# A change to a kernel

A Trainium2 kernel in raw Bass. Each change is traced through the code before it is run; then its result is given, and at the end why.

## The inputs

From the reference program:

~~~python
D_MODEL = 2048
BATCH = 1
SEQ = 256
DEPTH = 1
CTX_LEN = 256
GRID_W = 64
EPS = 1e-6
F32 = jnp.float32
S5_WIDTH = D_MODEL // 2
S5_GROUP = 16
S5_GROUPS = S5_WIDTH // S5_GROUP
S5_STATE = 64
SCAN_CHUNK = 128
LRU_WIDTH = D_MODEL // 2
LRU_HEADS = 16
LRU_BLOCK = LRU_WIDTH // LRU_HEADS
LRU_C = 8.0
CONV_W = 4
CONV_PAD_LO = (CONV_W - 1) // 2
CONV_PAD_HI = CONV_W - 1 - CONV_PAD_LO
N_KEYS = 128
N_EXPERTS = N_KEYS * N_KEYS
PEER_HEADS = 8
PEER_TOPK = 16
PEER_DKEY = 256
PEER_HALF = PEER_DKEY // 2
TOKEN_BLOCK = 128
IN_WIDTH = S5_WIDTH + 2 * LRU_WIDTH + 2 * D_MODEL
kernel_name = 'hybrid_s5_rglru_peer_dit'
~~~

The reference program's inputs, by name, type and shape:

~~~text
x: float32 [1, 256, 2048]
c: float32 [1, 2048]
ctx: float32 [1, 256, 2048]
c_ctx: float32 [2048]
w_ada: float32 [1, 2048, 12288]
b_ada: float32 [1, 12288]
g_norm1: float32 [1, 2048]
w_in: float32 [1, 2048, 7168]
s5_a_re: float32 [1, 2, 64, 64]
s5_a_im: float32 [1, 2, 64, 64]
s5_log_dt: float32 [1, 2, 64]
s5_b_re: float32 [1, 2, 64, 64, 16]
s5_b_im: float32 [1, 2, 64, 64, 16]
s5_c_re: float32 [1, 2, 64, 16, 64]
s5_c_im: float32 [1, 2, 64, 16, 64]
s5_d: float32 [1, 1024]
s5_w_glu: float32 [1, 1024, 1024]
lru_conv_w: float32 [1, 4, 1024]
lru_conv_b: float32 [1, 1024]
lru_lambda: float32 [1, 2, 1024]
lru_w_r: float32 [1, 2, 16, 64, 64]
lru_b_r: float32 [1, 2, 1024]
lru_w_i: float32 [1, 2, 16, 64, 64]
lru_b_i: float32 [1, 2, 1024]
w_proj_a: float32 [1, 1024, 2048]
w_proj_b: float32 [1, 1024, 2048]
w_out: float32 [1, 2048, 2048]
g_norm2: float32 [1, 2048]
peer_w_query: float32 [1, 2048, 2048]
peer_sub_keys: float32 [1, 2, 128, 128]
peer_u: float32 [1, 16384, 2048]
peer_v: float32 [1, 16384, 2048]
g_final: float32 [2048]
~~~

## The kernel

This version passes the check below. Parts that the changes do not touch are left out, as marked.

~~~python
from contextlib import ExitStack
import numpy as np
import concourse.bass as bass
from concourse import mybir
F32 = mybir.dt.float32
U32 = mybir.dt.uint32
ALU = mybir.AluOpType
ACT = mybir.ActivationFunctionType
AX = mybir.AxisListType
P = 128
D = 2048
T = 256
KD = D // P
W = D // 2
KW = W // P
GRID_W = 64
ROWS = T // GRID_W
EPS = 1e-6
LRU_C = 8.0
CONV = 4
G, H, N, Q = 64, 16, 64, 8
NC = 2 * T // Q
NL = T // Q
GS = 4
NSTAGE = G // GS
NLAG = 2 * Q - 1
COLS = 256
FIRST_CHUNKS = (1, 0)
LATE_CHUNKS = (2, 3, 4, 5)
UK = 8
RING = 5
NKEYS, HEADS, TOPK = 128, 8, 16
NV, NDIAG = 5, 6
EARLY_HEADS = 5
# ... lines 35 to 37 left out
PI = float(np.nextafter(np.float32(np.pi), np.float32(0)))
MAGIC = 1.5 * 2 ** 23
LOWEST = -3.0e38
def build(nc, t):
    ctx = ExitStack()
    with ctx:
        def sb(name, shape, dt=F32, stack=ctx):
            return stack.enter_context(nc.sbuf_tensor(name, shape, dt))[(slice(None),) * len(shape)]
        def sem(name):
            return ctx.enter_context(nc.semaphore(name))
        gates_dram = nc.dram_tensor("gates_dram", (2 * KD, P, T), F32, kind="Internal").ap()
        mods_dram = nc.dram_tensor("mods_dram", (2, 6 * D), F32, kind="Internal").ap()
        u_dram = nc.dram_tensor("u_dram", (KW, P, Q, NC), F32, kind="Internal").ap()
        y_dram = nc.dram_tensor("y_dram", (Q, H, G, NL), F32, kind="Internal").ap()
        w_ring = sb("w_ring", [P, RING, UK, COLS])
        ident = sb("ident", [P, P])
        mT = sb("mT", [P, KD, T])
        w_in = t["w_in"].rearrange("a (k p) n -> a p k n", p=P)[0]
# ... lines 56 to 68 left out
        def plan(src, slot, freed):
            uses[slot] += 1
            units.append((src, slot, freed_by[slot], uses[slot]))
            freed_by[slot] = freed
            return len(units) - 1
        n_pairs, n_ada = [0], [0]
        def plan_ada(chunk, k, slot):
            n_ada[0] += 1
            return plan(t["w_ada"][0, k * P:(k + 1) * P, chunk * D:(chunk + 1) * D], slot, (ada_used, n_ada[0]))
        def first_half(w, c, slot):
            n_pairs[0] += 1
            return plan(w[:, 0:UK, c * COLS:(c + 1) * COLS], slot, (unit_done, n_pairs[0]))
        def second_half(w, c, slot, s, count):
            return plan(w[:, UK:KD, c * COLS:(c + 1) * COLS], slot, (s, count))
        ada_at = [plan_ada(c, k, (KD * i + k) % RING) for i, c in enumerate(FIRST_CHUNKS) for k in range(KD)]
        late = [(c, k) for c in LATE_CHUNKS for k in range(KD)]
        wide = [W // COLS + c for c in range(W // COLS)] + list(range(W // COLS))
        after_wide = [2 * W // COLS + c for c in range(W // COLS)] + [3 * W // COLS + s for s in range(NSTAGE)]
        pairs = wide + after_wide
        turn = (2, 0, 1)
        pair_at = [[0, 0] for _ in pairs]
        def plan_first(n, slot):
            pair_at[n][0] = first_half(w_in, pairs[n], slot)
        def plan_second(n, slot):
            pair_at[n][1] = second_half(w_in, pairs[n], slot, acc_full, 2 * n + 2)
# ... lines 94 to 103 left out
        def next_slot():
            n_slot[0] = (n_slot[0] + 1) % RING
            return (n_slot[0] + RING - 1) % RING
# ... lines 107 to 114 left out
        NFIN = D // COLS
# ... lines 116 to 123 left out
        def load_unit(eng, u):
            src, slot, freed, _ = units[u]
            if freed is not None:
                eng.wait_ge(freed[0], freed[1])
            dst = w_ring[:, slot]
            if len(src.shape) == 2:
                dst = row_view(dst)
            eng.dma_start(dst, src).then_inc(w_in_sem[slot], 16)
        def unit(pe, u):
            pe.wait_ge(w_in_sem[units[u][1]], 16 * units[u][3])
            return w_ring[:, units[u][1]]
        mixer(nc, t, ctx, sem, w_ring, ident, mT, units, load_unit, unit, (ada_at, pair_at, glu_at, fin_at),
              acc_full, acc_free, unit_done, ada_used, fin_full, fin_used, mods_dram, u_dram, y_dram, gates_dram)
        peer(nc, t, sem, w_ring, ident, mT, units, load_unit, unit, unit_done,
             out_full, out_used, q_full, q_used, mods_dram)
def row_view(slot):
    return slot.rearrange("p k n -> p (k n)")
def stepper(eng, s):
    count = {}
    def link(ins, signal=None):
        x = s if signal is None else signal
        count[id(x)] = count.get(id(x), 0) + 1
        ins.then_inc(x, 1)
        eng.wait_ge(x, count[id(x)])
    return link
def mixer(nc, t, ctx, sem, w_ring, ident, mT, units, load_unit, unit, places, acc_full, acc_free, unit_done,
          ada_used, fin_full, fin_used, mods_dram, u_dram, y_dram, gates_dram):
    ada_at, pair_at, glu_at, fin_at = places
    with ExitStack() as st:
        def sb(name, shape, dt=F32):
            return st.enter_context(nc.sbuf_tensor(name, shape, dt))[(slice(None),) * len(shape)]
        ps = st.enter_context(nc.psum_tensor("ps", [P, 8, 512], F32))[:, :, :]
# ... lines 156 to 173 left out
        U = nT[:, :, 0:T].rearrange("p k (g c) -> p k g c", g=GS)
# ... lines 175 to 188 left out
        big = sb("big", [P, 14656])
        xt = [big[:, i * D:(i + 1) * D] for i in range(4)]
        cnat = big[:, 4 * D:4 * D + 2 * KW * P].rearrange("p (r g n) -> p r g n", r=2, g=KW)
        anat = big[0:G, 4 * D + 2048:4 * D + 2048 + 256].rearrange("p (r n) -> p r n", r=2)
        dnat = big[0:G, 4 * D + 2304:4 * D + 2320]
        btmp = big[:, 4 * D + 2320:4 * D + 2320 + 2 * G * H].rearrange("p (r g h) -> p r g h", r=2, g=G)
        pw = big[:, 12560:12560 + 2 * 9 * G].rearrange("p (r g j) -> p r g j", r=2, g=G)
        o = [0]
        def take(n):
            o[0] += n
            return big[:, o[0] - n:o[0]]
        vraw = take(2 * 512).rearrange("p (b n) -> p b n", b=2)
        xc = take(4 * 512).rearrange("p (b n) -> p b n", b=4)
        rt = take(6 * 512).rearrange("p (b d n) -> p b d n", b=3, d=2)
        ig = take(6 * 512).rearrange("p (b d n) -> p b d n", b=3, d=2)
        ag = take(6 * 512).rearrange("p (b d n) -> p b d n", b=3, d=2)
        ltmp = take(2 * 512).rearrange("p (d n) -> p d n", d=2)
        o[0] = 0
        M = take(3 * 2 * GS * Q * H).rearrange("p (b r g n h) -> p b r g n h", b=3, r=2, g=GS, n=Q)
        Mt = take(GS * Q * H).rearrange("p (g n h) -> p g n h", g=GS, n=Q)
        PB = take(2 * GS * P).rearrange("p (r g s h) -> p r g s h", r=2, g=GS, s=Q)
        PBt = take(GS * P).rearrange("p (g s h) -> p g s h", g=GS, s=Q)
        PT = take(2 * 2 * GS * P).rearrange("p (b r g n) -> p b r g n", b=2, r=2, g=GS)
        kst = take(GS * NLAG * H).rearrange("p (g n h) -> p g n h", g=GS, n=NLAG)
        Tz = take(2 * GS * P).rearrange("p (b g n) -> p b g n", b=2, g=GS)
        rot = take(2 * 2 * GS * NC).rearrange("p (b x g c) -> p b x g c", b=2, x=2, g=GS)
        rtmp = take(GS * NC).rearrange("p (g c) -> p g c", g=GS)
        Ssb = take(2 * GS * NC).rearrange("p (r g c) -> p r g c", r=2, g=GS)
        Sr = take(2 * GS * NC).rearrange("p (r g c) -> p r g c", r=2, g=GS)
        St = take(2 * GS * NC).rearrange("p (r g c) -> p r g c", r=2, g=GS)
        Rt = take(2 * 2 * GS * NC).rearrange("p (b r g c) -> p b r g c", b=2, r=2, g=GS)
        Hs = take(2 * 2 * GS * NL).rearrange("p (b r g c) -> p b r g c", b=2, r=2, g=GS)
        ysb = take(2 * GS * NL).rearrange("p (b g c) -> p b g c", b=2, g=GS)
        assert o[0] <= 14656, o
        o[0] = 0
        z5 = mT[:, KW:KD, :].rearrange("p k (s c) -> p k s c", s=Q)
        sg = take(2 * T).rearrange("p (b n) -> p b n", b=2)
        ya = take(KW * T).rearrange("p (k n) -> p k n", k=KW)
        yb = take(KW * T).rearrange("p (k n) -> p k n", k=KW)
        sgate = take(2 * 2 * 512).rearrange("p (b x n) -> p b x n", b=2, x=2)
        mt2 = take(2 * 512).rearrange("p (x n) -> p x n", x=2)
        id0, id_ready = sem("id0"), sem("id_ready")
        x_in = [sem(f"x_in{i}") for i in range(4)]
        crow_in, rows_in, s5_in, b_in = sem("crow_in"), sem("rows_in"), sem("s5_in"), sem("b_in")
        bd_zero, bd_in = sem("bd_zero"), sem("bd_in")
        silu_sig, silu_done, tr_setup, cols_done = sem("silu_sig"), sem("silu_done"), sem("tr_setup"), sem("cols_done")
        tr_s5, s5cols = sem("tr_s5"), sem("s5cols")
        ss_done, ms_done, rstd_done, xn_done = sem("ss_done"), sem("ms_done"), sem("rstd_done"), sem("xn_done")
        dt_done, re_done, tanh_done, th_done, sin_done = (sem("dt_done"), sem("re_done"), sem("tanh_done"),
                                                           sem("th_done"), sem("sin_done"))
        mod_free, sel_done, nt_raw = sem("mod_free"), sem("sel_done"), sem("nt_raw")
        bb_ready, kz_full, kz_done = sem("bb_ready"), sem("kz_full"), sem("kz_done")
        gst_out, sgate_in = [sem("gst_out0"), sem("gst_out1")], [sem("sgate_in0"), sem("sgate_in1")]
        gt_done = sem("gt_done")
        labs, lexp, sp_done = sem("labs"), sem("lexp"), sem("sp_done")
        mods_out = [sem("mods_out0"), sem("mods_out1")]
        mrow_in, norm_ready, scol_zero = sem("mrow_in"), sem("norm_ready"), sem("scol_zero")
        nt_tr, nt_ctx, nt_lat = sem("nt_tr"), sem("nt_ctx"), sem("nt_lat")
        conv_done, g_full, g_sig, et_done, q_ready, sq_done, lru_done = (
            sem("conv_done"), sem("g_full"), sem("g_sig"), sem("et_done"), sem("q_ready"), sem("sq_done"),
            sem("lru_done"))
        u_out, u_in, zu_free = sem("u_out"), sem("u_in"), sem("zu_free")
        m_done, pb_done, k_full, x_full, pt_done = (sem("m_done"), sem("pb_done"), sem("k_full"),
                                                    sem("x_full"), sem("pt_done"))
        t_in = [sem("t_in0"), sem("t_in1")]
        s_full, ssb_done, h_done, y_full, ysb_done = (sem("s_full"), sem("ssb_done"), sem("h_done"), sem("y_full"),
                                                       sem("ysb_done"))
        y_out, z5_in = [sem("y_out0"), sem("y_out1")], sem("z5_in")
        s5_setup, ssb_read = sem("s5_setup"), sem("ssb_read")
        k_copied, mi_done, rot_done = sem("k_copied"), sem("mi_done"), sem("rot_done")
        gg_done, yb_done, sg_done, ya_done, sgate_done = (sem("gg_done"), sem("yb_done"), sem("sg_done"),
                                                          sem("ya_done"), sem("sgate_done"))
        dve, act_s, pool_s = sem("dve_step"), sem("act_step"), sem("pool_step")
        block = st.enter_context(nc.Block())
        V0, U0, G0 = 0, 8, 16
        S0 = G0 + KW
        L0 = S0 + 2 * NSTAGE
        STAGE_UNITS = pair_at[S0 // 2][0]
        NUNITS_HERE = fin_at[-1] + 1
        NFIRST, NLATE = len(FIRST_CHUNKS), len(LATE_CHUNKS)
        def toeplitz(sp, s):
            sp.wait_ge(k_copied, 3 * s + 3)
            if s >= 2:
                sp.wait_ge(y_full, s - 1)
            kv = kst.rearrange("p g n h -> p g (n h)")
            for i in range(Q):
                sp.dma_start(Tz[i * H:(i + 1) * H, s % 2], kv[0:H, :, (Q - 1 - i) * H:(2 * Q - 1 - i) * H])\
                  .then_inc(t_in[s % 2], 16)
        @block.sync
        def _(sp):
            crow_v = crow[:, :]
            sp.dma_start(crow_v[0:KD], t["c"].rearrange("a (k p) -> (a k) p", p=P)).then_inc(crow_in, 16)
            sp.dma_start(crow_v[KD:2 * KD], t["c_ctx"].rearrange("(k p) -> k p", p=P)).then_inc(crow_in, 16)
            for u in range(RING):
                load_unit(sp, u)
            sp.dma_start(prow[0:32], t["lru_conv_w"].rearrange("a w (k p) -> (a w k) p", p=P)).then_inc(rows_in, 16)
            sp.dma_start(prow[32:40], t["lru_conv_b"].rearrange("a (k p) -> (a k) p", p=P)).then_inc(rows_in, 16)
            sp.dma_start(prow[40:56], t["lru_lambda"].rearrange("a d (k p) -> (a d k) p", p=P)).then_inc(rows_in, 16)
            sp.dma_start(prow[56:72], t["lru_b_r"].rearrange("a d (k p) -> (a d k) p", p=P)).then_inc(rows_in, 16)
            sp.dma_start(prow[72:88], t["lru_b_i"].rearrange("a d (k p) -> (a d k) p", p=P)).then_inc(rows_in, 16)
            sp.dma_start(mrow[0:32], t["b_ada"][0, 0:2 * D].rearrange("(k p) -> k p", p=P)).then_inc(mrow_in, 16)
            sp.dma_start(mrow[32:48], t["g_norm1"].rearrange("a (k p) -> (a k) p", p=P)).then_inc(mrow_in, 16)
            for u in range(RING, NUNITS_HERE + RING):
                s, x = divmod(u - STAGE_UNITS, 2)
                if x == 1 and 3 <= s < NSTAGE + 3:
                    toeplitz(sp, s - 3)
                load_unit(sp, u)
        @block.gpsimd
        def _(pool):
            link = stepper(pool, pool_s)
            pool.memset(ident[:], 0.0).then_inc(id0, 1)
            pool.wait_ge(id0, 1)
            pool.affine_select(out=ident[:], in_=ident[:], compare_op=ALU.not_equal, fill=1.0, base=0,
                               pattern=[[-1, P]], channel_multiplier=1).then_inc(id_ready, 1)
            for r, name in enumerate(("s5_a_re", "s5_a_im")):
# ... lines 304 to 327 left out
            def store_mods(q):
                pool.wait_ge(mod_free, NFIRST + q + 1)
                rows = mod_rows[0:P:32, q % 2]
                at = LATE_CHUNKS[q] * D
                pool.dma_start(mods_dram[0, at:at + D].rearrange("(j n) -> j n", j=4), rows).then_inc(mods_out[q % 2], 16)
# ... lines 333 to 357 left out
            def imaginary_product(s):
                if s >= 3:
                    pool.wait_ge(y_full, s - 2)
                g = slice(s * GS, (s + 1) * GS)
                pool.tensor_tensor(M[:, s % 3, 1], pwq[:, 0, g, :].unsqueeze(3).to_broadcast([P, GS, Q, H]),
                                   Cc[:, 1, g, :].unsqueeze(2).to_broadcast([P, GS, Q, H]), ALU.mult)\
                    .then_inc(mi_done, 1)
            def rotations(s):
# ... lines 366 to 369 left out
                A_ = [ea[:, r, g, :].unsqueeze(3).to_broadcast(sh) for r in range(2)]
                B_ = [eb[:, r, g, :].unsqueeze(2).to_broadcast(sh) for r in range(2)]
# ... lines 372 to 378 left out
                for r in range(2):
                    ins = pool.tensor_tensor(Rt[:, s % 2, r], notfirst[:].unsqueeze(1).to_broadcast([P, GS, NC]),
                                             sm[:, 11, g].unsqueeze(2).to_broadcast([P, GS, NC]), ALU.mult)
                    if r == 0:
                        link(ins)
                    else:
                        ins.then_inc(rot_done, 1)
                        pool.wait_ge(rot_done, s + 1)
# ... lines 387 to 389 left out
            def store_gates(s):
                pool.wait_ge(acc_free, S0 + 2 * s + 2)
                pool.dma_start(gates_dram[2 * s:2 * s + 2].rearrange("k p n -> p k n"), gst[:, s % 2])\
                    .then_inc(gst_out[s % 2], 16)
            def store_y(s):
                pool.wait_ge(ysb_done, s + 1)
                pool.dma_start(y_dram[:, :, s * GS:(s + 1) * GS, :].rearrange("s h g c -> (s h) g c"),
                               ysb[:, s % 2]).then_inc(y_out[s % 2], 16)
            imaginary_product(0)
            build_pb(0)
            for s in range(NSTAGE + 2):
                if s + 1 < NSTAGE:
                    imaginary_product(s + 1)
                if s < NSTAGE:
                    rotations(s)
                if 1 <= s <= NSTAGE:
                    store_gates(s - 1)
                if s >= 2:
                    store_y(s - 2)
                if s + 1 < NSTAGE:
                    build_pb(s + 1)
            for i in range(2):
                pool.wait_ge(gst_out[i], 16 * NSTAGE // 2)
                pool.wait_ge(mods_out[i], 16 * NLATE // 2)
            pool.wait_ge(acc_free, L0)
# ... lines 415 to 422 left out
        def _(act):
            link = stepper(act, act_s)
            for i in range(4):
                src = (t["ctx"] if i < 2 else t["x"])[0, (i % 2) * P:(i % 2 + 1) * P, :]
                act.dma_start(xt[i], src).then_inc(x_in[i], 16)
            act.wait_ge(crow_in, 32)
# ... lines 429 to 445 left out
            for i in range(4):
                act.activation(xt[i], xt[i], ACT.Copy, scale=xss[:, 4 + i:5 + i]).then_inc(xn_done, 1)
            def first_rows(q):
                act.wait_ge(ada_used, KD * (q + 1))
                act.activation(part[:, q], ps[:, q, :], ACT.Copy).then_inc(mod_free, 1)
            first_rows(0)
            for k in range(KD):
                act.wait_ge(nt_tr, k + 1)
                act.activation(nT[:, k, :], ps[:, 2 + k % 4, :], ACT.Copy).then_inc(nt_raw, 1)
            first_rows(1)
            act.wait_ge(norm_ready, 1)
# ... lines 457 to 460 left out
            def late_rows(q):
                act.wait_ge(ada_used, KD * (NFIRST + q + 1))
                if q >= 2:
                    act.wait_ge(mods_out[q % 2], 16 * (q // 2))
                act.activation(mod_rows[:, q % 2], ps[:, 6 + q % 2, :], ACT.Copy).then_inc(mod_free, 1)
            def gates(k):
                b = k % 3
# ... lines 468 to 482 left out
            def roots(k):
                act.wait_ge(q_ready, k + 1)
                for d in range(2):
                    act.activation(rt[:, k % 3, d, :], rt[:, k % 3, d, :], ACT.Sqrt).then_inc(sq_done, 1)
            for i in range(2 * KW):
                if i and i % 4 == 0:
                    late_rows(i // 4 - 1)
                act.wait_ge(acc_full, V0 + i + 1)
                if i < KW:
                    if i >= 2:
                        act.wait_ge(conv_done, i - 1)
                    link(act.activation(vraw[:, i % 2, 0:T], ps[:, i % 2, 0:T], ACT.Copy))
                    act.activation(vraw[:, i % 2, T:2 * T].rearrange("p (w r) -> p w r", r=ROWS),
                                   ps[:, i % 2, T:2 * T].rearrange("p (r w) -> p w r", w=GRID_W), ACT.Copy)\
                        .then_inc(acc_free, 1)
                else:
                    k = i - KW
                    if k >= 2:
                        act.wait_ge(u_out, 16 * (k - 1))
                    act.activation(zu[:, k % 2], ps[:, i % 2, :].rearrange("p (c s) -> p s c", s=Q), ACT.Copy)\
                        .then_inc(acc_free, 1)
                if 1 <= i <= KW:
                    gates(i - 1)
                if 2 <= i <= KW + 1:
                    roots(i - 2)
            late_rows(NLATE - 1)
            def evac_pt(s):
                act.wait_ge(x_full, s + 1)
                if s >= 2:
                    act.wait_ge(s_full, s - 1)
                act.activation(PT[:, s % 2].rearrange("p r g n -> p r (g n)"), ps[:, 4:6, :], ACT.Copy)\
                    .then_inc(pt_done, 1)
            def evac_kst(s):
                act.wait_ge(k_full, 2 * s + 2)
                if s >= 1:
                    act.wait_ge(t_in[(s - 1) % 2], 16 * Q * ((s - 1) // 2 + 1))
                for x in range(2):
                    act.activation(kst[0:H, :, Q * x:Q * x + Q - 1, :],
                                   ps[0:H, 2 + x, 0:GS * (Q - 1) * H].rearrange("p (g n h) -> p g n h", g=GS, h=H),
                                   ACT.Copy).then_inc(k_copied, 1)
                if s == 0:
                    act.wait_ge(kz_done, 2)
                act.activation(kst[0:H, :, Q - 1, :], kzero[:, s * GS:(s + 1) * GS, :], ACT.Copy).then_inc(k_copied, 1)
            def evac_s(s):
                act.wait_ge(s_full, s + 1)
                if s >= 1:
                    act.wait_ge(ssb_read, s)
                v = ps[:, 6, :].rearrange("p (x c) -> p x c", c=NC)
                o_ = Ssb.rearrange("p r g c -> p (r g) c")
                act.activation(o_[0:N], v[0:N], ACT.Copy).then_inc(ssb_done, 1)
                for h_ in range(2):
                    c = slice(h_ * NL, (h_ + 1) * NL)
                    act.activation(o_[N:P, :, c], v[N:P, :, c][:, :, ::-1], ACT.Copy).then_inc(ssb_done, 1)
            def evac_y(s):
                act.wait_ge(y_full, s + 1)
                if s >= 2:
                    act.wait_ge(y_out[s % 2], 16 * (s // 2))
                act.activation(ysb[:, s % 2].rearrange("p g c -> p (g c)"), ps[:, 7, 0:GS * NL], ACT.Gelu_apprx_tanh)\
                    .then_inc(ysb_done, 1)
            for k in range(KW):
                act.wait_ge(acc_full, G0 + k + 1)
                if k >= 2:
                    act.wait_ge(yb_done, k - 1)
                else:
                    act.wait_ge(mods_out[k], 16 * NLATE // 2)
                act.activation(gst[:, k % 2, 0], ps[:, k % 2, 0:T], ACT.Gelu_apprx_tanh).then_inc(acc_free, 1)
            def gate(s, j):
                a = S0 + 2 * s + j
                act.wait_ge(acc_full, a + 1)
                if s == 0:
                    act.wait_ge(yb_done, KW)
                if s >= 2:
                    act.wait_ge(gst_out[s % 2], 16 * (s // 2))
                act.activation(gst[:, s % 2, j], ps[:, a % 2, 0:T], ACT.Sigmoid).then_inc(acc_free, 1)
            def load_z5(k):
                for i in range(2):
                    act.wait_ge(y_out[i], 16 * (k + 1))
                for g in range(8):
                    act.dma_start(z5[g * H:(g + 1) * H, k], y_dram[:, :, k * 8 + g, :].rearrange("s h c -> h s c"))\
                        .then_inc(z5_in, 16)
            for s in range(NSTAGE + 1):
                if s >= 5 and s % 2 == 1:
                    load_z5((s - 5) // 2)
                if s < NSTAGE:
                    gate(s, 0)
                    evac_pt(s)
                    evac_kst(s)
                    gate(s, 1)
                if 1 <= s <= NSTAGE:
                    evac_y(s - 1)
                if s < NSTAGE:
                    evac_s(s)
            load_z5(KW - 2)
            load_z5(KW - 1)
            act.wait_ge(h_done, NSTAGE * 4)
            for k in range(KW):
                act.wait_ge(acc_full, L0 + k + 1)
                if k >= 2:
                    act.wait_ge(ya_done, k - 1)
                act.activation(sg[:, k % 2], ps[:, k % 2, 0:T], ACT.Sigmoid).then_inc(acc_free, 1)
        @block.vector
        def _(v):
            link = stepper(v, dve)
            v.memset(notfirst[:], 1.0).then_inc(dve, 1)
            link_base = [1]
            v.wait_ge(dve, 1)
            def step(ins):
                link_base[0] += 1
                ins.then_inc(dve, 1)
                v.wait_ge(dve, link_base[0])
            tt, tsc, stt = v.tensor_tensor, v.tensor_scalar, v.scalar_tensor_tensor
            step(v.memset(notfirst[:, 0:1], 0.0))
            v.memset(scol[:], 0.0).then_inc(scol_zero, 1)
            v.wait_ge(scol_zero, 1)
            v.wait_ge(silu_sig, 1)
            tt(crow[:], crow[:], crow_sig, ALU.mult).then_inc(silu_done, 1)
            v.wait_ge(tr_setup, 1)
            v.tensor_copy(scol[:, :, 0:2], ps[:, 2, 0:32].rearrange("p (j k) -> p k j", j=2)).then_inc(cols_done, 1)
            v.wait_ge(tr_setup, 3)
            step(v.tensor_copy(pcol[:], ps[:, 2, 32:120]))
            step(v.tensor_copy(bcol[:], ps[:, 2, 128:176]))
            lam = pcol[:, 40:56]
            step(tsc(lsm[:, 2], lam, -1.0, None, ALU.mult))
            tt(lsm[:, 0], lam, lsm[:, 2], ALU.max).then_inc(labs, 1)
            v.wait_ge(lexp, 1)
            step(tsc(lsm[:, 3], lsm[:, 1], 2.0, None, ALU.add))
# ... lines 609 to 624 left out
            DT, AR, AI, RE, IM, TH, RED, SN, SH = 1, 2, 3, 4, 5, 6, 7, 8, 9
# ... lines 626 to 630 left out
            for b in range(4):
                tsc(Cc[:, b // 2, (b % 2) * 32:(b % 2) * 32 + 32, :].rearrange("p g h -> p (g h)"),
                    ps[:, 4 + b, :], -1.0 if b >= 2 else 1.0, None, ALU.mult).then_inc(s5_setup, 1)
            v.wait_ge(s5_setup, 4)
            v.wait_ge(dt_done, 1)
# ... lines 636 to 667 left out
            def cmul(o_re, o_im, ar, ai, br, bi, t1, t2):
                step(tt(t1, ai, bi, ALU.mult))
                step(tt(t2, ar, bi, ALU.mult))
                step(tt(o_re, ar, br, ALU.mult))
                step(tt(o_im, ai, br, ALU.mult))
                step(tt(o_re, o_re, t1, ALU.subtract))
                step(tt(o_im, o_im, t2, ALU.add))
            def chain(dst, n, base_re, base_im):
                step(v.memset(dst[:, 0, :, 0:1], 1.0))
                step(v.memset(dst[:, 1, :, 0:1], 0.0))
                step(v.tensor_copy(dst[:, 0, :, 1], base_re))
                step(v.tensor_copy(dst[:, 1, :, 1], base_im))
                for j in range(2, n):
                    cmul(dst[:, 0, :, j], dst[:, 1, :, j], dst[:, 0, :, j - 1], dst[:, 1, :, j - 1], base_re, base_im,
                         s_(6), s_(7))
# ... lines 683 to 688 left out
            def square(o_re, o_im, a_re, a_im):
                step(tt(s_(6), a_re, a_re, ALU.mult))
                step(tt(s_(7), a_im, a_im, ALU.mult))
                step(stt(o_im, a_re, 2.0, a_im, ALU.mult, ALU.mult))
                step(tt(o_re, s_(6), s_(7), ALU.subtract))
# ... lines 694 to 722 left out
            def conv(k):
# ... lines 724 to 730 left out
                for j in (0, 2, 3):
# ... lines 732 to 736 left out
                    if j < 3:
                        step(ins)
                    else:
                        ins.then_inc(conv_done, 1)
                        v.wait_ge(conv_done, k + 1)
            def q_of(k):
                v.wait_ge(et_done, 4 * k + 4)
                b = k % 3
                step(tt(ltmp, ag[:, b], ag[:, b], ALU.mult))
                stt(rt[:, b], ltmp, 1.0, rt[:, b], ALU.add, ALU.mult).then_inc(q_ready, 1)
                v.wait_ge(q_ready, k + 1)
# ... lines 748 to 774 left out
            tt(Bb[:, 1], Bb[:, 1], btmp[:, 1], ALU.add).then_inc(bb_ready, 1)
            step(tt(kzero[:], ident[0:H, 0:H].unsqueeze(1).to_broadcast([H, G, H]),
                    dT[:].unsqueeze(2).to_broadcast([H, G, H]), ALU.mult))
            v.wait_ge(bb_ready, 2)
# ... lines 779 to 783 left out
            def build_m(s):
# ... lines 785 to 787 left out
                if s >= 3:
                    v.wait_ge(y_full, s - 2)
                step(tt(M[:, b, 0], pr, c_r, ALU.mult))
                step(tt(Mt, pi, c_i, ALU.mult))
# ... lines 792 to 796 left out
            def state_scan(s):
                v.wait_ge(ssb_done, 3 * s + 3)
                v.wait_ge(rot_done, s + 1)
                for r, x in ((0, Sr), (1, St)):
                    ins = tt(x, Ssb, rot[:, s % 2, r:r + 1].to_broadcast([P, 2, GS, NC]), ALU.mult)
                    if r == 0:
                        step(ins)
                    else:
                        ins.then_inc(ssb_read, 1)
                        v.wait_ge(ssb_read, s + 1)
# ... lines 807 to 809 left out
                step(v.tensor_tensor_scan(fl(St), fl(Rt[:, s % 2]), fl(Sr), 0.0, ALU.mult, ALU.add))
                c = slice(NL - 1, 2 * NL - 1)
                gc = Sr[:, :, :, 0:NL]
                gs = Sr[:, :, :, NL:2 * NL]
                step(tt(gc, St[:, :, :, c], rot[:, s % 2, 0:1, :, c].to_broadcast([P, 2, GS, NL]), ALU.mult))
                step(tt(gs, St[:, :, :, c], rot[:, s % 2, 1:2, :, c].to_broadcast([P, 2, GS, NL]), ALU.mult))
                if s >= 2:
                    v.wait_ge(y_full, s - 1)
                for lo, hi, d in ((0, N, 1), (N, P, -1)):
                    h_ = Hs[lo:hi, s % 2]
                    tt(h_[:, 0, :, ::d], gc[lo:hi, 0], gs[lo:hi, 1], ALU.subtract).then_inc(h_done, 1)
                    tt(h_[:, 1, :, ::d], gc[lo:hi, 1], gs[lo:hi, 0], ALU.add).then_inc(h_done, 1)
# ... lines 822 to 830 left out
            build_m(0)
            for s in range(NSTAGE + 1):
                if s >= 1:
                    state_scan(s - 1)
                if s + 1 < NSTAGE:
                    build_m(s + 1)
            v.wait_ge(acc_full, L0 + 1)
# ... lines 838 to 852 left out
        def _(pe):
            pe.wait_ge(id_ready, 1)
            pe.wait_ge(silu_done, 1)
            pe.transpose(ps[:, 2, 0:32], crow[:], ident[0:32, 0:32]).then_inc(tr_setup, 1)
            pe.wait_ge(cols_done, 1)
            def free(a):
                if a >= 2:
                    pe.wait_ge(acc_free, a - 1)
            ada_n = [0]
            def ada_unit(bank):
                k = ada_n[0] % KD
                w = row_view(unit(pe, ada_at[ada_n[0]]))
                ada_n[0] += 1
                for j in range(4):
                    last = pe.matmul(ps[32 * j:32 * j + 32, bank, :], scol[:, k, :], w[:, j * 512:(j + 1) * 512],
                                     start=(k == 0), stop=(k == KD - 1))
                last.then_inc(ada_used, 1)
            def late_units():
                q, k = divmod(ada_n[0] - NFIRST * KD, KD)
                if k == 0 and q >= 2:
                    pe.wait_ge(mod_free, NFIRST + q - 1)
                ada_unit(6 + q % 2)
            def mod_columns(q):
                pe.wait_ge(mod_free, q + 1)
                for i in range(4):
                    last = pe.matmul(ps[:, 7 - q, 8 * i:8 * i + 8].rearrange("p (j r) -> p j r", j=4),
                                     part[:, q, i * P:(i + 1) * P],
                                     ident.rearrange("p (j c) -> p j c", j=4)[:, :, 0:2], start=True, stop=True)
                last.then_inc(sel_done, 1)
            def columns(a, lo, hi, beside=None):
                w = [unit(pe, u) for u in pair_at[a // 2]]
                for j in range(2):
                    free(a + j)
                    for k in range(KD):
                        if a + j == 0:
                            pe.wait_ge(nt_ctx, k + 1)
                            pe.wait_ge(nt_lat, k + 1)
                        last = pe.matmul(ps[:, (a + j) % 2, 0:hi - lo], w[k // UK][:, k % UK, j * P:(j + 1) * P],
                                         nT[:, k, lo:hi], start=(k == 0), stop=(k == KD - 1))
                        if j == 1 and k == UK - 1:
                            last.then_inc(unit_done, 1)
                        elif k == KD - 1:
                            last.then_inc(acc_full, 1)
                        if beside is not None and k % 4 == 3:
                            beside()
                    yield
            def lag_zero():
                pe.wait_ge(bb_ready, 2)
                pe.wait_ge(s5_setup, 4)
                for g in range(G):
                    for r in range(2):
                        last = pe.matmul(ps[0:H, 4 + g // 32, (g % 32) * H:(g % 32 + 1) * H], Bb[:, r, g, :],
                                         Cc[:, r, g, :], start=(r == 0), stop=(r == 1))
                    if g % 32 == 31:
                        last.then_inc(kz_full, 1)
            for k in range(4):
                ada_unit(0)
            pe.wait_ge(rows_in, 16 * 5)
            pe.transpose(ps[:, 2, 32:120], prow[:], ident[0:88, 0:88]).then_inc(tr_setup, 1)
            pe.wait_ge(mrow_in, 16 * 2)
            pe.transpose(ps[:, 2, 128:176], mrow[:], ident[0:48, 0:48]).then_inc(tr_setup, 1)
            for k in range(4, 6):
                ada_unit(0)
            pe.wait_ge(s5_in, 16 * 9)
            for r in range(2):
                pe.transpose(ps[:, 3, r * G:(r + 1) * G], anat[:, r], ident[0:G, 0:G])
            pe.transpose(ps[0:H, 3, 2 * G:3 * G], dnat, ident[0:G, 0:G]).then_inc(tr_s5, 1)
            for r in range(2):
                for k in range(KW):
                    last = pe.transpose(ps[:, 4 + 2 * r + k // 4, (k % 4) * P:(k % 4 + 1) * P], cnat[:, r, k], ident[:])
            last.then_inc(tr_s5, 1)
            for k in range(6, KD):
# ... lines 925 to 927 left out
            for k in range(KD):
                if k >= 4:
                    pe.wait_ge(nt_raw, k - 3)
                for i in range(4):
                    last = pe.transpose(ps[:, 2 + k % 4, i * P:(i + 1) * P], xt[i][:, k * P:(k + 1) * P], ident[:])
                last.then_inc(nt_tr, 1)
            mod_columns(0)
# ... lines 935 to 937 left out
            def gates(k):
                pe.wait_ge(conv_done, k + 1)
                if k >= 1:
                    pe.wait_ge(g_sig, 4 * k)
                else:
                    pe.wait_ge(bd_in, 16 * 8)
                for i in range(4):
                    pe.matmul(ps[:, 2 + i, :], (bd, bd2)[i // 2][:, k, i % 2, :], xc[:, k % 4], start=True, stop=True)\
                        .then_inc(g_full, 1)
            i = 0
# ... lines 948 to 956 left out
            def s5_params(s):
                b = s % 3
                pe.wait_ge(m_done, s + 1)
                if s >= 1:
                    pe.wait_ge(k_copied, 3 * s)
                else:
                    pe.wait_ge(g_sig, 4 * KW)
                nk = (Q - 1) * H
                for g in range(GS):
                    for r in range(2):
                        for x, part in ((1, slice(0, N)), (0, slice(N, P))):
                            last = pe.matmul(ps[0:H, 2 + x, g * nk:(g + 1) * nk], Bb[part, r, s * GS + g, :],
                                             M[part, b, r, g, 1 - x:Q - x, :].rearrange("p n h -> p (n h)"),
                                             start=(r == 0), stop=(r == 1))
                            if r == 1 and g == GS - 1:
                                last.then_inc(k_full, 1)
                pe.wait_ge(pb_done, s + 1)
                if s >= 1:
                    pe.wait_ge(pt_done, s)
                for r in range(2):
                    for g in range(GS):
                        last = pe.transpose(ps[:, 4 + r, g * P:(g + 1) * P], PB[:, r, g].rearrange("p s h -> p (s h)"),
                                            ident[:])
                last.then_inc(x_full, 1)
            def s5_states(s):
                pe.wait_ge(pt_done, s + 1)
                pe.wait_ge(u_in, 16 * Q * GS)
                if s >= 1:
                    pe.wait_ge(ssb_done, 3 * s)
                for r in range(2):
                    for g in range(GS):
                        last = pe.matmul(ps[:, 6, (r * GS + g) * NC:(r * GS + g + 1) * NC], PT[:, s % 2, r, g, :],
                                         U[:, s, g, :], start=True, stop=True)
                last.then_inc(s_full, 1)
            def s5_out(s):
                b = s % 2
                pe.wait_ge(t_in[b], 16 * Q * (s // 2 + 1))
                pe.wait_ge(h_done, 4 * s + 4)
                if s >= 1:
                    pe.wait_ge(ysb_done, s)
                out = [ps[:, 7, g * NL:(g + 1) * NL] for g in range(GS)]
                for g in range(GS):
                    pe.matmul(out[g], Tz[:, b, g, :], U[:, s, g, NL:2 * NL], start=(g == 0), stop=False,
                              skip_group_check=True)
                    for r in range(2):
                        last = pe.matmul(out[g], M[:, s % 3, r, g].rearrange("p n h -> p (n h)"), Hs[:, b, r, g, :],
                                         start=False, stop=(g == GS - 1 and r == 1), skip_group_check=True)
                last.then_inc(y_full, 1)
            for s in range(NSTAGE + 1):
                if s < NSTAGE:
                    two = columns(S0 + 2 * s, T, 2 * T)
                    next(two)
                    s5_params(s)
                    next(two)
                if s >= 1:
                    s5_out(s - 1)
                if s < NSTAGE:
                    s5_states(s)
            pe.wait_ge(z5_in, 16 * 8 * KW)
            for c in range(KW // 2):
                w = unit(pe, glu_at[c])
                for j in range(2):
                    a = L0 + 2 * c + j
                    free(a)
                    for k in range(KW):
                        last = pe.matmul(ps[:, a % 2, 0:T], w[:, k, j * P:(j + 1) * P],
                                         z5[:, k].rearrange("p s c -> p (s c)"), start=(k == 0), stop=(k == KW - 1))
                    last.then_inc(acc_full, 1)
            pe.wait_ge(acc_free, L0 + KW)
            pe.wait_ge(ysb_done, NSTAGE)
            for c in range(D // COLS):
                if c >= 3:
                    pe.wait_ge(fin_used, 3 * (c - 2))
                if c == 0:
                    pe.wait_ge(ya_done, KW)
                    pe.wait_ge(yb_done, KW + 1)
                for x, y in enumerate((ya, yb)):
                    w = unit(pe, fin_at[2 * c + x])
                    for j in range(2):
                        for k in range(KW):
                            last = pe.matmul(ps[:, 2 + 2 * (c % 3) + x, j * T:(j + 1) * T], w[:, k, j * P:(j + 1) * P],
                                             y[:, k], start=(k == 0), stop=(k == KW - 1))
                    last.then_inc(fin_full, 1)
def peer(nc, t, sem, w_ring, ident, mT, units, load_unit, unit, unit_done, out_full, out_used, q_full, q_used,
         mods_dram):
    first = len(units) - 2 * 2 * (D // COLS)
    NCH = D // COLS
    NI = 2 * HEADS
    K = TOPK
    with ExitStack() as st:
        def sb(name, shape, dt=F32):
            return st.enter_context(nc.sbuf_tensor(name, shape, dt))[(slice(None),) * len(shape)]
        ps = st.enter_context(nc.psum_tensor("ps2", [P, 8, 512], F32))[:, :, :]
# ... lines 1050 to 1117 left out
        def _(pool):
# ... lines 1119 to 1126 left out
            pool.iota(iota16[:], pattern=[[1, K]], base=0, channel_multiplier=0,
                      allow_small_or_imprecise_dtypes=True).then_inc(iota_ready, 1)
            def gather(i, j, table, ring, landed, used):
                m = i * K + j
                n = len(ring)
                if m >= n:
                    pool.wait_ge(used, m - n + 1)
                pool.indirect_dma_start(ring[m % n], None, table,
                                        bass.IndirectOffsetOnAxis(ap=eidx[:, i % 3, j:j + 1], axis=0))\
                    .then_inc(landed[m % n], 16)
# ... lines 1137 to 1146 left out
        def _(act):
# ... lines 1148 to 1156 left out
            for k in range(KD // 2):
# ... lines 1158 to 1160 left out
                act.activation(fT[:, 2 * k:2 * k + 2, :].rearrange("p k n -> p (k n)"), ps[:, 2 + k % 2, :],
                               ACT.Copy).then_inc(ft_done, 1)
            def query_out(c):
                act.wait_ge(q_full, c + 1)
                if c >= 1:
                    act.wait_ge(sc_full, c)
                act.activation(qT.rearrange("p j n -> p (j n)"), ps[:, 4 + c % 2, :], ACT.Copy).then_inc(q_used, 1)
                act.wait_ge(sc_full, c + 1)
                act.activation(scores[:, :, 2 * c:2 * c + 2, :], ps[:, 6 + c % 2, :]
                               .rearrange("p (i j n) -> p i j n", i=2, j=2), ACT.Copy).then_inc(sc_done, 1)
            def exps(i):
                act.wait_ge(top_ready, i + 1)
                if i >= 2:
                    act.wait_ge(w_ready, i - 1)
                act.activation(prob[:, i % 2], ts[:, i % 2], ACT.Exp, bias=sml[:, i % 2, 0:1],
                               accum_out=sml[:, i % 2, 1:2]).then_inc(e_done, 1)
            def final_squares(i):
                act.wait_ge(y_used, i + 1)
                act.activation(f[:, i], h[:, i], ACT.Square, accum_out=rss[:, 4 + i:5 + i]).then_inc(fin_sq, 1)
            def final_root(i):
                act.wait_ge(fin_inv, i + 1)
                act.activation(rss[:, 6 + i:7 + i], rss[:, 6 + i:7 + i], ACT.Sqrt).then_inc(fin_rstd, 1)
# ... lines 1183 to 1185 left out
            for i in range(NI):
                if i + 1 < NI:
                    exps(i + 1)
                act.wait_ge(dots_done, i + 1)
                act.activation(gel[:, i % 2], hd[:, i % 2], ACT.Gelu_apprx_tanh).then_inc(gel_done, 1)
                if i == HEADS + 2:
                    final_squares(0)
# ... lines 1193 to 1195 left out
                for j in range(K):
                    m = i * K + j
                    if j == K // 2 and EARLY_HEADS + i < HEADS:
                        query_out(EARLY_HEADS + i)
                    if m >= NDIAG:
                        act.wait_ge(v_used, m - NDIAG + 1)
                    act.activation(diag[:, m % NDIAG], ident[:], ACT.Copy, scale=wgt[:, i % 2, j:j + 1])\
                        .then_inc(diag_done, 1)
            final_squares(1)
# ... lines 1205 to 1208 left out
            def step(ins):
                n[0] += 1
                ins.then_inc(dve3, 1)
                v.wait_ge(dve3, n[0])
# ... lines 1213 to 1246 left out
            def top16(vals, idx, src, rest):
                step(v.max(vals[:, 0:8], src))
                step(v.max_index(idx[:, 0:8], vals[:, 0:8], src))
                step(v.match_replace(rest, vals[:, 0:8], src, LOWEST))
                step(v.max(vals[:, 8:16], rest))
                step(v.max_index(idx[:, 8:16], vals[:, 8:16], rest))
# ... lines 1253 to 1280 left out
            def add_experts(i):
                v.wait_ge(v_used, (i + 1) * HEADS * K)
                acc = ps[:, 4 * i:4 * i + 4, :].rearrange("p c n -> p (c n)")
                step(v.tensor_tensor(f[:, i], acc, gate2, ALU.mult))
                v.tensor_tensor(h[:, i], h[:, i], f[:, i], ALU.add).then_inc(y_used, 1)
            def final_inverse(i):
                v.wait_ge(fin_sq, i + 1)
                step(v.tensor_scalar(rss[:, 6 + i:7 + i], rss[:, 4 + i:5 + i], 1.0 / D, EPS, ALU.mult, ALU.add))
                v.reciprocal(rss[:, 6 + i:7 + i], rss[:, 6 + i:7 + i]).then_inc(fin_inv, 1)
            def final_scale(i):
                v.wait_ge(fin_rstd, i + 1)
                v.scalar_tensor_tensor(h[:, i], h[:, i], rss[:, 6 + i:7 + i], gf, ALU.mult, ALU.mult)\
                    .then_inc(fin_done, 1)
# ... lines 1294 to 1329 left out
        def _(pe):
            pe.wait_ge(sk_in, 16)
            for s in range(2):
                last = pe.transpose(ps[:, 6, s * P:(s + 1) * P], skn[:, s], ident[:])
            last.then_inc(sk_tr, 1)
            for c in range(NCH):
# ... lines 1336 to 1338 left out
                for i in range(2):
                    for k in range(KD):
                        last = pe.matmul(ps[:, c % 2, i * COLS:(i + 1) * COLS], mT[:, k, i * P:(i + 1) * P],
                                         w[k // UK][:, k % UK, :], start=(k == 0), stop=(k == KD - 1))
                        if i == 1 and k == UK - 1:
                            last.then_inc(unit_done, 1)
                last.then_inc(out_full, 1)
            for k in range(KD):
                pe.wait_ge(f_ready, 2 * (k // 4 + 1))
                if k >= 4 and k % 2 == 0:
                    pe.wait_ge(ft_done, k // 2 - 1)
                for i in range(2):
                    last = pe.transpose(ps[:, 2 + k // 2 % 2, (k % 2) * T + i * P:(k % 2) * T + (i + 1) * P],
                                        f[:, i, k * P:(k + 1) * P], ident[:])
                if k % 2 == 1:
                    last.then_inc(ft_tr, 1)
            pe.wait_ge(sk_done, 1)
            def query(c):
# ... lines 1357 to 1359 left out
                for j in range(2):
                    for k in range(KD):
                        if c == 0 and j == 0 and k % 2 == 0:
                            pe.wait_ge(ft_done, k // 2 + 1)
                        last = pe.matmul(ps[:, 4 + c % 2, j * T:(j + 1) * T], w[k // UK][:, k % UK, j * P:(j + 1) * P],
                                         fT[:, k, :], start=(k == 0), stop=(k == KD - 1))
                        if j == 1 and k == UK - 1:
                            last.then_inc(unit_done, 1)
                last.then_inc(q_full, 1)
# ... lines 1369 to 1371 left out
                for i in range(2):
                    for j in range(2):
                        last = pe.matmul(ps[:, 6 + c % 2, (2 * i + j) * P:(2 * i + j + 1) * P],
                                         qT[:, j, i * P:(i + 1) * P], skT[:, j], start=True, stop=True)
                last.then_inc(sc_full, 1)
            for c in range(EARLY_HEADS):
# ... lines 1378 to 1380 left out
            for m in range(NI * K):
                i, j = divmod(m, K)
                if j == K // 2 and EARLY_HEADS + i < HEADS:
                    query(EARLY_HEADS + i)
                if m == HEADS * K:
# ... lines 1386 to 1393 left out
_INS = ['x', 'c', 'ctx', 'c_ctx', 'w_ada', 'b_ada', 'g_norm1', 'w_in', 's5_a_re', 's5_a_im', 's5_log_dt', 's5_b_re',
# ... lines 1395 to 1397 left out
def kernel(**inputs):
    import concourse.bacc as _bacc
    from concourse.bass_utils import run_bass_kernel_spmd as _run
    nc = _bacc.Bacc("TRN2", target_bir_lowering=False, num_devices=1)
    arrays, aps = {}, {}
    for name in _INS:
        a = np.ascontiguousarray(inputs[name])
        arrays[f"in_{name}"] = a
        aps[name] = nc.dram_tensor(f"in_{name}", a.shape, mybir.dt.from_np(a.dtype), kind="ExternalInput").ap()
    aps["out"] = nc.dram_tensor("out_0", (1, T, D), F32, kind="ExternalOutput").ap()
# ... lines 1408 to 1411 left out
~~~

## The check

Each version is built for the chip and then run in the instruction-level simulator with its race detector on. The run must end, and the outputs must be finite and agree with the reference within bounds. A version can fail by a data race, a semaphore race, a deadlock, NaN or inf, wrong values, a read of memory that it has not written, or a refusal by the build. The simulator fills memory that was never written with NaN and refuses most reads of bytes that still belong to an earlier tile.

## Change 1, to the kernel above

~~~diff
--- before.py
+++ after.py
@@ -219,6 +219,7 @@
         Rt = take(2 * 2 * GS * NC).rearrange("p (b r g c) -> p b r g c", b=2, r=2, g=GS)
         Hs = take(2 * 2 * GS * NL).rearrange("p (b r g c) -> p b r g c", b=2, r=2, g=GS)
         ysb = take(2 * GS * NL).rearrange("p (b g c) -> p b g c", b=2, g=GS)
+        yT = take(P)
         assert o[0] <= 14656, o
         o[0] = 0
         z5 = mT[:, KW:KD, :].rearrange("p k (s c) -> p k s c", s=Q)
@@ -253,6 +254,7 @@
         t_in = [sem("t_in0"), sem("t_in1")]
         s_full, ssb_done, h_done, y_full, ysb_done = (sem("s_full"), sem("ssb_done"), sem("h_done"), sem("y_full"),
                                                        sem("ysb_done"))
+        yt_done, y_tr = sem("yt_done"), sem("y_tr")
         y_out, z5_in = [sem("y_out0"), sem("y_out1")], sem("z5_in")
         s5_setup, ssb_read = sem("s5_setup"), sem("ssb_read")
         k_copied, mi_done, rot_done = sem("k_copied"), sem("mi_done"), sem("rot_done")
@@ -533,11 +535,16 @@
                 for h_ in range(2):
                     c = slice(h_ * NL, (h_ + 1) * NL)
                     act.activation(o_[N:P, :, c], v[N:P, :, c][:, :, ::-1], ACT.Copy).then_inc(ssb_done, 1)
+            def evac_yt(s):
+                act.wait_ge(y_full, s + 1)
+                if s >= 1:
+                    act.wait_ge(y_tr, s)
+                act.activation(yT, ps[:, 7, 0:P], ACT.Copy).then_inc(yt_done, 1)
             def evac_y(s):
-                act.wait_ge(y_full, s + 1)
+                act.wait_ge(y_tr, s + 1)
                 if s >= 2:
                     act.wait_ge(y_out[s % 2], 16 * (s // 2))
-                act.activation(ysb[:, s % 2].rearrange("p g c -> p (g c)"), ps[:, 7, 0:GS * NL], ACT.Gelu_apprx_tanh)\
+                act.activation(ysb[:, s % 2].rearrange("p g c -> p (g c)"), ps[:, 7, P:2 * P], ACT.Gelu_apprx_tanh)\
                     .then_inc(ysb_done, 1)
             for k in range(KW):
                 act.wait_ge(acc_full, G0 + k + 1)
@@ -568,10 +575,12 @@
                     evac_pt(s)
                     evac_kst(s)
                     gate(s, 1)
-                if 1 <= s <= NSTAGE:
-                    evac_y(s - 1)
+                if s >= 1:
+                    evac_yt(s - 1)
                 if s < NSTAGE:
                     evac_s(s)
+                if s >= 1:
+                    evac_y(s - 1)
             load_z5(KW - 2)
             load_z5(KW - 1)
             act.wait_ge(h_done, NSTAGE * 4)
@@ -993,15 +1002,21 @@
                 pe.wait_ge(t_in[b], 16 * Q * (s // 2 + 1))
                 pe.wait_ge(h_done, 4 * s + 4)
                 if s >= 1:
+                    pe.wait_ge(yt_done, s)
+                for n in range(3):
+                    for g in range(GS):
+                        out = ps[g * NL:(g + 1) * NL, 7, 0:P]
+                        if n == 0:
+                            last = pe.matmul(out, U[:, s, g, NL:2 * NL], Tz[:, b, g, :], start=True, stop=False)
+                        else:
+                            last = pe.matmul(out, Hs[:, b, n - 1, g, :], M[:, s % 3, n - 1, g]
+                                             .rearrange("p n h -> p (n h)"), start=False, stop=(n == 2))
+                last.then_inc(y_full, 1)
+            def s5_out_rows(s):
+                pe.wait_ge(yt_done, s + 1)
+                if s >= 1:
                     pe.wait_ge(ysb_done, s)
-                out = [ps[:, 7, g * NL:(g + 1) * NL] for g in range(GS)]
-                for g in range(GS):
-                    pe.matmul(out[g], Tz[:, b, g, :], U[:, s, g, NL:2 * NL], start=(g == 0), stop=False,
-                              skip_group_check=True)
-                    for r in range(2):
-                        last = pe.matmul(out[g], M[:, s % 3, r, g].rearrange("p n h -> p (n h)"), Hs[:, b, r, g, :],
-                                         start=False, stop=(g == GS - 1 and r == 1), skip_group_check=True)
-                last.then_inc(y_full, 1)
+                pe.transpose(ps[:, 7, P:2 * P], yT, ident[:]).then_inc(y_tr, 1)
             for s in range(NSTAGE + 1):
                 if s < NSTAGE:
                     two = columns(S0 + 2 * s, T, 2 * T)
@@ -1012,6 +1027,8 @@
                     s5_out(s - 1)
                 if s < NSTAGE:
                     s5_states(s)
+                if s >= 1:
+                    s5_out_rows(s - 1)
             pe.wait_ge(z5_in, 16 * 8 * KW)
             for c in range(KW // 2):
                 w = unit(pe, glu_at[c])
~~~

### Trace

1. The diff in order:
 - `yT = take(P)`: 128 more fp32 columns of `big`.
 - Two new semaphores, `yt_done` and `y_tr`.
 - ACT: a new `evac_yt` copies bank 7 columns 0:128 to `yT`. `evac_y` now waits on `y_tr` and reads bank 7 columns 128:256.
 - ACT loop: `evac_yt(s-1)`, `evac_s(s)`, `evac_y(s-1)`.
 - PE `s5_out`: stationary and moving operands are swapped, the outputs lie on partitions 32g of bank 7, and the wait on `ysb_done` becomes one on `yt_done`.
 - PE `s5_out_rows`: a transpose into bank 7 columns 128:256, called after `s5_states`.

2. Space, in fp32 columns. M 3072, Mt 512, PB 1024, PBt 512, PT 2048, kst 960, Tz 1024 and rot 1024 make 10176. Then rtmp 256, Ssb/Sr/St 1536, Rt 1024, Hs 512 and ysb 256 make 13760. `yT` takes 13760:13888, under 14656. `pw` ends at 12560 + 1152 = 13712, and the gate carve ends at 13312, so neither printed view overlaps `yT`. Closed.

3. Is the product right? Before, out[n,c] was the sum over p of Tz[p,n]·U[p,c]. Now the stationary operand is `U[:, s, g, NL:2 * NL]`, [128,32], and the moving one is `Tz[:, b, g, :]`, [128,128], which gives out[c,n]. `Hs` [128,32] against `M` [128,128] is transposed in the same way. Rows are (g,c), columns (n,h). The fp32 transpose gives rows (n,h) and columns (g,c), which is the layout of `ysb`. The values agree.

4. Is the output placement legal? Starts 0, 32, 64, 96 with 32 columns of weights are column tiles, as in `ada_unit`'s `ps[32 * j:32 * j + 32, bank, :]`. Four groups are open at once in bank 7, each with `start=True`. The Trainium skill's PSUM page says a first matmul clears the bits of its bank only on the quadrants it writes, so the four groups do not clear each other. Each group has its start at n=0 and its stop at n=2. `ada_unit` interleaves four quadrants over k in the same way without `skip_group_check`. Closed.

5. Does the transpose break an open accumulation? `s5_out_rows(s)` waits for `yt_done` s+1, after `y_full`, so all groups of s are finished; s+1 begins again with `start=True`. No harm.

6. `yT` reuse: `evac_yt(s)` waits `y_tr >= s`, so transpose s-1 has read `yT`. The transpose of s waits `yt_done >= s+1`. For s=0 there is no earlier reader. Ordered both ways.

7. Deadlock? Trip s=1. PE: columns, params, `s5_out(0)` (h_done 4, from `evac_s(0)` in ACT trip 0), `s5_states(1)`, then `s5_out_rows(0)`, waiting for `yt_done` 1. ACT: gates, pt, kst, `evac_yt(0)` (y_full 1), `evac_s(1)` (s_full 2), `evac_y(0)` (y_tr 1). PE never waits for something ACT does later.
 A middle trip, s=5: `s5_out_rows(4)` waits `ysb_done >= 4`, which is `evac_y(3)`, at the end of ACT trip 4, needing y_tr 4 from PE trip 4 and the store of stage 1. `load_z5(0)` in trip 5 needs the stores of stages 0 and 1.
 Last, s=16: `s5_out(15)`, then rows(15); ACT does `evac_yt(15)` and `evac_y(15)`; PE later waits `ysb_done` 16. No cycle in the printed lines.

8. Other users of `y_full` (M, Tz, Hs reuse): `last.then_inc(y_full, 1)` sits on the final matmul, and matmuls complete in program order, so all reads of M, Tz and Hs precede it. Closed.

9. The removed wait. The old `s5_out(s)` had `pe.wait_ge(ysb_done, s)`, so bank 7 was idle when PE wrote it again. The new one has `pe.wait_ge(yt_done, s)`, which covers `evac_yt(s-1)` only. `evac_y(s-1)` also reads bank 7, columns 128:256, on all partitions. Question: does anything order `evac_y(s-1)` before the matmuls of `s5_out(s)`? The bytes are disjoint (0:128 against 128:256), but the bank and all four quadrants are the same.

10. Follow the waits for s=4. `evac_y(3)` is the last act of ACT trip 4. `s5_out(4)` is in PE trip 5. PE waits before it:
 - `free` in columns: `acc_free` S0+9 and S0+10, which are `gate(4,0)` and `gate(4,1)`, earlier in ACT trip 4.
 - `k_copied` 15: `evac_kst(4)`, earlier in trip 4.
 - `pt_done` 5: `evac_pt(4)`, earlier.
 - `yt_done` 4: `evac_yt(3)`, earlier in trip 4.
 - `h_done` 20: `state_scan(4)`, which needs `ssb_done` 15, `evac_s(4)`, which stands just before `evac_y(3)` in trip 4.
 - `t_in`: toeplitz(4), needing `k_copied` 15.
 - `ysb_done` in `s5_out_rows(3)`: `>= 3`, which is `evac_y(2)`.

11. Indirect routes. `pb_done` 6 comes from `build_pb(5)` in Pool trip 4, after `store_y(2)`, which waits `ysb_done` 3: one short. `rot_done` 5 is in the same Pool trip. The next ACT signal after `evac_y(3)` that PE takes is `pt_done` 6, in `s5_states(5)`, after `s5_out(4)`. Parts of rotations, state_scan, build_m and build_pb are left out; the printed lines show no route.

12. So PE matmuls of stage s and ACT's Gelu read of stage s-1 are unordered on bank 7. The Trainium skill's PSUM page says two engines touching one bank and quadrant at once collide even at disjoint columns, and that guarding is by bank, not address. In time the gap is wide: PE runs 32 column matmuls and the parameter matmuls of a stage between the transpose and `s5_out(s)`, while the Gelu read is one short ACTIVATE that starts on `y_tr`. An actual overlap is improbable; a detector working by order rather than by time would report it. It repeats for every s from 1 to 15.

13. Other bank 7 pairs: transpose s against `evac_yt(s)` is ordered by `yt_done`; transpose s against `evac_y(s-1)` by `ysb_done >= s`; `s5_out(s)` against `evac_yt(s-1)` by `yt_done`. At the end `pe.wait_ge(ysb_done, NSTAGE)` covers the projection's use of banks 6 and 7. Only the pair of step 9 is open.

14. Weighing. Arithmetic, space, tiling, deadlock and `yT` close. What remains is the unordered bank 7 access of `s5_out(s)` and `evac_y(s-1)`, a bank conflict that no printed semaphore prevents. If the detector compares only bytes or only actual instants, the version would pass with right values. The forecast is a bank conflict reported as a race, first at s=1.

Verdict before the run: it fails with a data race (chance of passing: 40 in 100).

### Result

The version failed with a data race.

~~~text
PsumBankConflict: PSUM bank conflict (core 0): PE WRITE(ps) and the earlier Activation READ(ps) both use PSUM bank 7, partitions 0-31, and nothing orders them: the earlier instruction is Activation instruction #189 and engine PE is only synchronized with Activation instructions through #188.
Prior Instruction I-1633 : ACT Activation wait:S[y_tr]>=1 out=[dt.float32@big_set+13504:[[14656, 128], [1, 128]]] in=[dt.float32@ps_set+3712:[[4096, 128], [1, 128]], 0, 1, 0] func=ActivationFunctionType.Gelu_apprx_tanh  update:S[ysb_done]++1
Current Instruction I-5049 :  PE Matmult wait:S[yt_done]>=1 out=[dt.float32@ps_set+3584:[[4096, 32], [1, 128]]] in=[dt.float32@big_set+8640:[[14656, 128], [1, 128]], dt.float32@nT_set+544:[[8192, 128], [1, 32]]] start_tensor_calc=True stop_tensor_calc=False tile_size=(128, 32) tile_position=(0, 0) 
~~~

## Trying a fix

Steps 9 to 12 found this. Activation #189, waiting `y_tr` >= 1, is `evac_y(0)`; the PE matmul waiting `yt_done` >= 1 opens `s5_out(1)`. The replaced `ysb_done` wait must return there; it also covers the earlier `evac_yt(s-1)`.

~~~diff
--- before.py
+++ after.py
@@ -1003,5 +1003,5 @@
                 pe.wait_ge(h_done, 4 * s + 4)
                 if s >= 1:
-                    pe.wait_ge(yt_done, s)
+                    pe.wait_ge(ysb_done, s)
                 for n in range(3):
                     for g in range(GS):
~~~

Count s of `ysb_done` puts `evac_y(s-1)` before the matmuls of `s5_out(s)`, for every s from 1. It cannot close a cycle: `evac_y(s-1)` needs the transpose from the previous PE trip and, for s of 3 or more, the store of stage s-3. The old kernel held the same wait. What remains is a fault that the stop at s=1 hid, perhaps a left-out user of `big` under `yT`; that seems unlikely. Chance of passing: 88 in 100.

The patched version passed the check.

The run confirms that the order missing at bank 7 was the only fault the check met; the chip was not tried. The patch cures it: `s5_out(s)` now follows the Gelu read of stage s-1. The `ysb_done` wait kept in `s5_out_rows` became redundant. The forecast's left-out user of `big` was a guess, and the run reported no such fault.

## Why change 1 failed

The deciding rule is the Trainium skill's PSUM page: guard by bank and quadrant, not by address, so disjoint columns give no safety.

Before the change, `pe.wait_ge(ysb_done, s)` in `s5_out` protected the bank, whose one reader in the stage loop was `evac_y`.

On a chip, an actual overlap would raise the collision error and could give wrong data. Whether the two would overlap is not run: the pair is unordered, but other work usually separates them.

The trace in hindsight. Steps 9 to 11 decided it: the removed wait, then the enumeration of what PE had waited for, which recounts correctly, including `ysb_done` 3 being one short of 4.

Step 12 is false for the last trip. It says "PE runs 32 column matmuls and the parameter matmuls of a stage between the transpose and `s5_out(s)`" and that this repeats for s from 1 to 15. For s=15, `s5_out(15)` runs in PE trip 16, where `if s < NSTAGE` skips both, so 0 such matmuls intervene; only its own waits, such as `h_done` 64, hold it. The step also says that the Gelu read starts on `y_tr`; from `evac_y(2)` on, it waits for `y_out` as well.

Step 11 rested partly on left-out lines. The first result settles that doubt for s=1, and step 14's: the detector judges by order and bank.

To carry over. When a PSUM bank gains a second evacuation and a PE wait is moved to the first one's semaphore, check that the next PE write to a quadrant of that bank still waits for the last read of that quadrant, even at disjoint columns. Check the final trip of the loop separately, since the work that separated the two may be skipped there.
